# A change to a kernel

A Trainium2 kernel in raw Bass. Each change is traced through the code before it is run; then its result is given, and at the end why.

## The inputs

From the reference program:

~~~python
D_MODEL = 2048
BATCH = 1
SEQ = 256
DEPTH = 1
HEAD_DIM = 128
N_MIX_HEADS = D_MODEL // HEAD_DIM
NSA_HEADS = N_MIX_HEADS // 2
NSA_KV_GROUPS = 2
NSA_HPG = NSA_HEADS // NSA_KV_GROUPS
NSA_CMP_STRIDE = 16
NSA_CMP_LEN = 2 * NSA_CMP_STRIDE
NSA_SEL_BLOCK = 64
NSA_TOPN = 16
NSA_WINDOW = 512
NSA_FORCE_BONUS = 1.0e4
MOBA_HEADS = N_MIX_HEADS - NSA_HEADS
MOBA_BLOCK = 256
MOBA_TOPK = 3
Q_BLK = 64
MEM_LEN = 256
XA_HEADS = 4
XA_DIM = 128
PEER_HEADS = 8
PEER_NKEYS = 128
PEER_NEXPERTS = PEER_NKEYS * PEER_NKEYS
PEER_QDIM = 256
PEER_TOPK = 16
PEER_TOK_BLK = 128
DN_ALPHA = (2 * DEPTH) ** 0.25
DN_BETA = (8 * DEPTH) ** -0.25
LN_EPS = 1e-5
NSA_Q_COLS = NSA_HEADS * HEAD_DIM
NSA_KV_COLS = NSA_KV_GROUPS * HEAD_DIM
NSA_GATE_COLS = NSA_HEADS * 3
MOBA_COLS = MOBA_HEADS * HEAD_DIM
IN_SPLITS = [NSA_Q_COLS] + [NSA_KV_COLS] * 6 + [NSA_GATE_COLS] + [MOBA_COLS] * 3
IN_COLS = sum(IN_SPLITS)
kernel_name = 'nsa_moba_peer_deepnorm_hybrid'
def setup_inputs(seed: int = 0) -> dict:
    key = jax.random.key(seed)
    ks = jax.random.split(key, 24)
    nrm = lambda k, shape, s: jax.random.normal(k, shape, jnp.float32) * s
    L = DEPTH
    return {
        'x': nrm(ks[0], (BATCH, SEQ, D_MODEL), 1.0),
        'mem': nrm(ks[1], (BATCH, MEM_LEN, D_MODEL), 1.0),
        'w_in': nrm(ks[2], (L, D_MODEL, IN_COLS), D_MODEL ** -0.5),
        'cmp_pe_k': nrm(ks[3], (L, NSA_CMP_LEN, HEAD_DIM), 0.1),
        'cmp_w1_k': nrm(ks[4], (L, NSA_CMP_LEN, HEAD_DIM, HEAD_DIM), (NSA_CMP_LEN * HEAD_DIM) ** -0.5),
        'cmp_w2_k': nrm(ks[5], (L, HEAD_DIM, HEAD_DIM), HEAD_DIM ** -0.5),
        'cmp_pe_v': nrm(ks[6], (L, NSA_CMP_LEN, HEAD_DIM), 0.1),
        'cmp_w1_v': nrm(ks[7], (L, NSA_CMP_LEN, HEAD_DIM, HEAD_DIM), (NSA_CMP_LEN * HEAD_DIM) ** -0.5),
        'cmp_w2_v': nrm(ks[8], (L, HEAD_DIM, HEAD_DIM), HEAD_DIM ** -0.5),
        'w_out': nrm(ks[9], (L, NSA_Q_COLS + MOBA_COLS, D_MODEL), DN_BETA * (NSA_Q_COLS + MOBA_COLS) ** -0.5),
        'ln1_g': 1.0 + nrm(ks[10], (L, D_MODEL), 0.01),
        'ln1_b': nrm(ks[11], (L, D_MODEL), 0.01),
        'xa_wq': nrm(ks[12], (L, D_MODEL, XA_HEADS * XA_DIM), D_MODEL ** -0.5),
        'xa_wkv': nrm(ks[13], (L, D_MODEL, 2 * XA_HEADS * XA_DIM), D_MODEL ** -0.5),
        'xa_wo': nrm(ks[14], (L, XA_HEADS * XA_DIM, D_MODEL), DN_BETA * (XA_HEADS * XA_DIM) ** -0.5),
        'ln2_g': 1.0 + nrm(ks[15], (L, D_MODEL), 0.01),
        'ln2_b': nrm(ks[16], (L, D_MODEL), 0.01),
        'peer_wq': nrm(ks[17], (L, D_MODEL, PEER_HEADS * PEER_QDIM), D_MODEL ** -0.5),
        'peer_subkeys': nrm(ks[18], (L, PEER_HEADS, 2, PEER_NKEYS, PEER_QDIM // 2), (PEER_QDIM // 2) ** -0.5),
        'peer_u': nrm(ks[19], (L, PEER_NEXPERTS, D_MODEL), D_MODEL ** -0.5),
        'peer_v': nrm(ks[20], (L, PEER_NEXPERTS, D_MODEL), DN_BETA),
        'ln3_g': 1.0 + nrm(ks[21], (L, D_MODEL), 0.01),
        'ln3_b': nrm(ks[22], (L, D_MODEL), 0.01),
    }
def setup_inputs(seed=0):
    import zlib
    import numpy as np
    out = dict(_drawn_inputs(seed))
    spreads = {}
    factors = {'cmp_pe_k': 7.832, 'ln3_g': 5.529, 'ln3_b': 5.651}
    for name, (base, spread) in spreads.items():
        noise = np.random.default_rng([zlib.crc32(name.encode()), seed]).standard_normal(out[name].shape)
        drawn = base * np.exp(spread * noise) if base else spread * noise
        out[name] = __import__('jax').numpy.asarray(drawn.astype(out[name].dtype))
    for name, factor in factors.items():
        out[name] = (out[name] * factor).astype(out[name].dtype)
    return out
~~~

## The kernel

This version passes the check below. Parts that the changes do not touch are left out, as marked.

~~~python
from contextlib import ExitStack
import concourse.bass as bass
from concourse import mybir
F32 = mybir.dt.float32
F32R = mybir.dt.float32r
U32 = mybir.dt.uint32
ALU = mybir.AluOpType
ACT = mybir.ActivationFunctionType
AX_X = mybir.AxisListType.X
P = 128
T = 256
TT = T // P
D = 2048
KO = D // P
# ... lines 15 to 18 left out
N_CMP = T // CMP_STRIDE - 1
# ... lines 20 to 30 left out
S_V = 17
S_MQK = 29
S_WOUT = 45
S_XK = 61
S_XV = 65
S_XQ = 69
S_XO = 73
S_PQ = 77
S_U0 = 93
CHUNKS = 128
S_V0 = S_U0 + CHUNKS
N_SLOTS = S_V0 + CHUNKS
R = 4
# ... lines 44 to 58 stand in the diff
A_X = 4
A_MIX = A_X + 4
A_MEM = A_MIX + 4
A_H1 = A_MEM + 8
A_XO = A_H1 + XA_H
A_H2 = A_XO + 8
W1K_AT, W1V_AT = 5, 14
W_LO, W_PAIR, W_TWICE, W_COLS = 256, 384, 448, 512
UNITS = 24
DEEP = 3
HALF = CHUNKS // 2
RU = 6
RAW = 5
RH = 3
RW = 4
GROWS_AT = (16, 28)
GROWS_AFTER = (11, 22)
KEPT = 3
ENDING = CHUNKS - KEPT
QUAD = 4
# ... lines 79 to 102 stand in the diff
    return min(DENSE_Q, ((k - CHOICE_S + 1) * KO - 1) // STEPS + 1)
def chunks_ahead(n):
    return CHOICE_S + n * STEPS // KO
def v_places():
    places, uses, held = [], [0] * (RAW + len(GROWS_AT)), {}
    for u in range(CHUNKS):
        if u % RU < RAW:
            held[u % RU] = u - CHUNKS
            uses[u % RU] += 1
    for c in range(CHUNKS):
        grown = [RAW + i for i, at in enumerate(GROWS_AT) if c >= at]
        free = [b for b in grown if b not in held]
        b = free[0] if free else min(list(range(RAW)) + grown, key=held.get)
# ... lines 116 to 120 left out
class Steps:
    def __init__(self, eng, sem):
        self.eng, self.sem, self.n = eng, sem, 0
    def done(self, ins):
        ins.then_inc(self.sem, 1)
        self.n += 1
    def settle(self):
        self.eng.wait_ge(self.sem, self.n)
def build(nc, a):
    with ExitStack() as ctx:
        def sb(name, shape, dt=F32, c=ctx):
            return c.enter_context(nc.sbuf_tensor(name, shape, dt))
        def sem(name):
            return ctx.enter_context(nc.semaphore(name))
        bank = [ctx.enter_context(nc.psum_tensor(f"bank{i}", [P, 512], F32)) for i in range(8)]
        with ExitStack() as c0:
# ... lines 137 to 139 left out
            act_split = sb("act_split", [P, KO, 2, T], F32R, c0)
        with ExitStack() as c0:
            slots = sb("slots", [P, RU, 2048], c=c0)
            w_front = sb("w_front", [P, HALF, ND], c=c0)
            rows = sb("rows", [P, BUFS, D], c=c0)
            hrow = sb("hrow", [P, D], c=c0)
# ... lines 146 to 154 left out
        ident = sb("ident", [P, P])
# ... lines 156 to 159 left out
        with ExitStack() as c0:
            act_raw = sb("act_raw", [P, KO, T], c=c0)
        with ExitStack() as c0:
            CW = T + 16
            cmpT = sb("cmpT", [P, 4, CW], F32, c0)
            hidT = sb("hidT", [P, 2, 32], F32, c0)
            pe_raw = sb("pe_raw", [P, 2, CMP_LEN], F32, c0)
            w2 = sb("w2", [P, 2, P], F32, c0)
            quarters = sb("quarters", [P, 2, P], F32, c0)
            join = sb("join", [P, 32], F32, c0)
        with ExitStack() as c0:
            heads = sb("heads", [P, KO, T], c=c0)
        with ExitStack() as c0:
# ... lines 173 to 181 stand in the diff
        hres = sb("hres", [P, TT, D])
        with ExitStack() as c1:
            with ExitStack() as c2:
                sb("below_w1", [P, 12, T], c=c2)
                w1 = sb("w1", [P, 2, 2048], c=c2)
            qkT = sb("qkT", [P, 28, T], c=c1)
            vN = sb("vN", [P, TT, 1536], c=c1)
            dist = sb("dist", [P, 384], c=c1)
            distc = sb("distc", [P, TT, NSA_H, 16], c=c1)
            maskc = sb("maskc", [P, TT, NSA_H, 16], c=c1)
            pT = sb("pT", [P, 2, 384], c=c1)
            zc = sb("zc", [P, TT, NSA_H, 16], c=c1)
            pc = sb("pc", [P, TT, NSA_H, 16], c=c1)
# ... lines 195 to 210 left out
        with ExitStack() as c1:
            mem_raw = sb("mem_raw", [P, KO, T], c=c1)
            with ExitStack() as c2:
                pq_first = sb("pq_first", [P, 2, 2048], F32R, c2)
            with ExitStack() as c2:
# ... lines 216 to 225 left out
                eixf = sb("eixf", [P, PAIRS], c=c2)
                eix = sb("eix", [P, PAIRS], U32, c2)
# ... lines 228 to 236 left out
            xr = sb("xr", [P, XA_H, 2], c=c1)
            gb = sb("gb", [P, 2, D], c=c1)
        with ExitStack() as c2:
            sb("below_cross", [P, 15008], c=c2)
            bcross = sb("bcross", [P, 2, T], c=c2)
        with ExitStack() as c2:
            high_c = sb("high_c", [P, 2048], F32R, c2)
        h2T = sb("h2T", [P, KO, NU])
        iota_row = sb("iota_row", [P, P])
        eidx = sb("eidx", [P, GATHERS], U32)
        eidx_b = sb("eidx_b", [P, FIRST], U32)
        bpair = sb("bpair", [P, FIRST])
        gpair = sb("gpair", [P, GATHERS])
# ... lines 250 to 256 stand in the diff
        actT_hi, actT_lo = act_split[:, :, 0, :], act_split[:, :, 1, :]
        SQUARES = [P, PEER_H, TOPK, TOPK]
        def weights(k):
            return (w_front if k < HALF else w_back)[:, k % HALF, :]
        def raw_slot(c):
            b, _, n = PLACES[c]
            if b < RAW:
                return slots[:, b, :], x_part[b], n + 1
            return grown[:, b - RAW, :], grown_landed[b - RAW], n + 1
        def split(c):
            b = PLACES[c][0]
            lo = low_slots[:, b, :] if b < RAW else low_grown[:, b - RAW, :]
            return (high_a[:], high_b[:], high_c[:])[c % RH], lo
# ... lines 270 to 366 left out
        hrow_landed = sem("hrow_landed")
        eix_ready = sem("eix_ready")
        eidx_landed = sem("eidx_landed")
        gpair_landed = sem("gpair_landed")
        row_landed = [sem(f"row_landed{i}") for i in range(BUFS)]
        row_used = sem("row_used")
        wpair_gelu = sem("wpair_gelu")
        weights_psum = sem("weights_psum")
        bpair_gelu = sem("bpair_gelu")
        finished_ready = sem("finished_ready")
        weighted_ready = sem("weighted_ready")
# ... lines 378 to 380 left out
        hdram = nc.dram_tensor("h2_rows", (P, TT, D), F32, kind="Internal").ap()
        block = ctx.enter_context(nc.Block())
        @block.sync
        def _(sp):
# ... lines 385 to 406 left out
            for u in range(CHUNKS):
# ... lines 408 to 412 left out
            for c in range(CHUNKS):
# ... lines 414 to 416 left out
                elif before < 0:
                    sp.wait_ge(u_done, CHUNKS + before + 1)
# ... lines 419 to 422 left out
            for n, t in enumerate((1, 0)):
# ... lines 424 to 429 left out
        def _(pool):
            st = Steps(pool, pool_step)
            st.done(pool.memset(ident[:], 0.0))
# ... lines 433 to 438 left out
            st.done(pool.affine_select(out=ident[:], in_=ident[:], compare_op=ALU.not_equal, fill=1.0, base=0,
# ... lines 440 to 448 left out
            for h in range(NSA_H):
                pool.tensor_scalar(distc[:, :, h, :], distc[:, :, h, :], SLOPES[2 * h], None, ALU.mult).then_inc(consts, 1)
# ... lines 451 to 453 left out
            for u in range(UNITS):
                pool.wait_ge(r_ready, u + 1)
                for t, (c0, c1) in enumerate(((0, P), (P, 384))):
                    pool.tensor_scalar(z[:, u % DEEP, c0:c1], z[:, u % DEEP, c0:c1], rr[:, u % DEEP, t:t + 1], None,
                                       ALU.mult).then_inc(p_ready, 1)
            pool.wait_ge(act_lo, A_MIX)
            pool.dma_start(hres[:], a["x"]).then_inc(res_landed, 16)
            pool.dma_start(mem_raw[:], a["memT"]).then_inc(mem_landed, 16)
            for k in range(2):
                if k:
                    pool.wait_ge(ln_ready, 8)
                for j, name in enumerate((f"ln{k + 1}_g", f"ln{k + 1}_b")):
                    pool.dma_start(gb[:, j, :], a[name].partition_broadcast(P)).then_inc(gb_landed, 16)
            pool.wait_ge(ln_ready, 16)
            pool.wait_ge(slots_done, S_PQ + 1)
            pool.dma_start(subk[:], a["subkT"]).then_inc(subk_landed, 16)
            pool.iota(iota_row[:], [[1, P]], base=0, channel_multiplier=0, allow_small_or_imprecise_dtypes=True).then_inc(consts, 1)
# ... lines 471 to 487 stand in the diff
                if n == 2 * BUFS:
                    pool.wait_ge(pick_ready, TT)
                    for half in range(2):
# ... lines 491 to 499 stand in the diff
                    for half in range(2):
                        pool.dma_start(hrow[half * NS:(half + 1) * NS, :], hdram[NS:P, 1, :]).then_inc(hrow_landed, 16)
                if n == FIRST + 2 * GATHERS - 12:
                    pool.wait_ge(w_ready, HALF)
                    pool.dma_start(hend[:], hdram).then_inc(hend_landed, 16)
                    for j, name in enumerate(("ln3_g", "ln3_b")):
                        pool.dma_start(gb3[:, j, :], a[name].partition_broadcast(P)).then_inc(gb_landed, 16)
                table, k = (a["peer_u"], n - FIRST) if n < FIRST + GATHERS else (a["peer_v"], n - FIRST - GATHERS)
                pool.indirect_dma_start(rows[:, n % BUFS, :], None, table,
                                        bass.IndirectOffsetOnAxis(ap=eidx[:, k:k + 1], axis=0)).then_inc(row_landed[n % BUFS], 16)
        @block.tensor
        def _(pe):
            PASSES = ((0, 0), (0, 1), (1, 0))
            ring = (ring_hi, ring_lo)
            act = (actT_hi, actT_lo)
            def block_slot(s, n, lap=None, fresh=None, tiles=(0, KO)):
                if tiles[0] == 0 and s > 1:
                    pe.wait_ge(lo_ready, s + 1 if lap is None else lap + (s + 1))
                for k in range(*tiles):
# ... lines 519 to 528 left out
                    last = pe.matmul(bank[n % 2][:, 0:T], lo[:, k * P:(k + 1) * P], actT_hi[:, k, :], start=False,
                                     stop=(k == KO - 1), skip_group_check=True)
                if tiles[1] == KO:
                    last.then_inc(slots_done, 1)
            def row_slot(s, q, nq, outs, fresh=None):
# ... lines 534 to 537 left out
                for t in range(TT):
                    for j in range(4):
                        k = 4 * q + j
                        for n, (x, w) in enumerate(PASSES):
# ... lines 542 to 585 left out
            for t in range(TT):
                last = pe.transpose(bank[7][:, t * P:(t + 1) * P], gateT[:, t * P:(t + 1) * P], ident[:])
# ... lines 588 to 609 left out
            for t in range(TT):
                last = pe.transpose(bank[7][:, t * P:(t + 1) * P], pc[:, t].rearrange("p h n -> p (h n)"), ident[:])
# ... lines 612 to 618 left out
            def turn(u):
# ... lines 620 to 622 left out
                for i in range(3):
                    last = pe.transpose(bank[6 + u % 2][:, i * P:(i + 1) * P], z[:, u % DEEP, i * P:(i + 1) * P], ident[:])
# ... lines 625 to 676 left out
            def turn_residual(kq, banks, ready):
                pe.wait_ge(ln_ready, ready)
                for t in range(TT):
                    for i in range(4):
                        k = 4 * kq + i
                        last = pe.transpose(bank[banks[t]][:, i * P:(i + 1) * P], hres[:, t, k * P:(k + 1) * P], ident[:])
# ... lines 683 to 690 left out
            def turn_weights(h):
# ... lines 692 to 694 left out
                for kb in range(2):
                    for t in range(TT):
                        c = kb * T + t * P
                        last = pe.transpose(bank[6 + h % 2][:, c:c + P], xp[:, h, t * T + kb * P:t * T + kb * P + P], ident[:])
# ... lines 699 to 725 left out
            for t in range(TT):
                for j in range(NQ):
# ... lines 728 to 730 left out
                    for i in range(4):
                        for n, (x, w) in enumerate(PASSES):
# ... lines 733 to 736 left out
            def turn_half(t, q):
# ... lines 738 to 741 left out
                for i in range(4):
                    k = 4 * q + i
                    last = pe.transpose(bank[PQ_BANKS[t][q]][:, i * P:(i + 1) * P], hres[:, t, k * P:(k + 1) * P], ident[:])
                last.then_inc(ht_done, 1)
            def half_slot(t, q):
# ... lines 747 to 752 left out
                tokens = slice(t * P, (t + 1) * P)
                for k in range(4 * q, 4 * q + 4):
                    pe.matmul(out[:].rearrange("p (c t) -> p c t", c=2)[:, :, tokens], hi[:, k * P:(k + 1) * P],
                              act_split[:, k, :, tokens], start=(t == 0 and k == 0), stop=False, skip_group_check=True)
                    last = pe.matmul(out[:, tokens], lo[:, k * P:(k + 1) * P], actT_hi[:, k, tokens], start=False,
                                     stop=(k == KO - 1), skip_group_check=True)
# ... lines 759 to 781 left out
            def unit(k, tiles=(0, KO)):
                if tiles[0] == 0:
                    pe.wait_ge(tb_out, N_U + k - 1)
                    pe.wait_ge(x_part[k % RU], 16 * (k // RU + 1))
                for ko in range(*tiles):
                    last = pe.matmul(bank[(N_U + k) % 2][:, 0:NU], slots[:, k % RU, ko * P:(ko + 1) * P], h2T[:, ko, :],
                                     start=(ko == 0), stop=(ko == KO - 1))
                if tiles[1] == KO:
                    last.then_inc(u_done, 1)
            def quad(n):
                pe.wait_ge(oh1_ready, n + 1)
                pe.wait_ge(oh2_ready, n + 1)
                if n >= 4:
                    if n - 4 < DENSE_Q:
# ... lines 796 to 801 left out
                last.then_inc(g_mm, 1)
            for k in range(CHOICE_S - 1):
                unit(k)
            for t in range(TT):
                pe.wait_ge(pick_ready, t + 1)
                for c in range(3):
                    last = pe.transpose(bank[2 + t][:, c * P:(c + 1) * P], pick[:, t, c].rearrange("p h k -> p (h k)"), ident[:])
                last.then_inc(idx_psum, 1)
            unit(CHOICE_S - 1)
            for n in range(DENSE_Q):
                quad(n)
                for step in range(n * STEPS, (n + 1) * STEPS):
                    unit(CHOICE_S + step // KO, (step % KO, step % KO + 1))
# ... lines 815 to 825 stand in the diff
                rest = bank[C_BANK + j]
                pe.matmul(rest[:, :], w_split[:, c % RW, W_PAIR:W_PAIR + P], hi[:, cols], start=first, stop=False,
                          skip_group_check=True)
                return pe.matmul(rest[0:NS, :], w_split[:, c % RW, P:ND], lo[:, cols], start=False, stop=final,
                                 skip_group_check=True)
            def whole_products(c, j, first, final):
                hi, lo = split(c)
                cols = slice(j * 512, (j + 1) * 512)
                whole = bank[V_BANKS[j]]
                pe.matmul(whole[:, :], w_split[:, c % RW, 0:P], hi[:, cols], start=first, stop=False, skip_group_check=True)
                pe.matmul(whole[:, :], w_split[:, c % RW, W_LO:W_LO + P], hi[:, cols], start=False, stop=False,
                          skip_group_check=True)
                return pe.matmul(whole[:, :], w_split[:, c % RW, 0:P], lo[:, cols], start=False, stop=final,
# ... lines 839 to 841 left out
            for c in range(ENDING):
                pe.wait_ge(w_ready, c + 1)
                pe.wait_ge(split_lo, c + 1)
                for j in range(NQ):
                    if c == 0 and j == 2:
                        pe.wait_ge(tb_out, N_U + CHUNKS)
# ... lines 848 to 850 left out
            def folded(j):
                pe.wait_ge(c_out, j + 1)
                cols = slice(j * 512, (j + 1) * 512)
                pe.matmul(bank[C_BANK + j][:, :], fold[:, NS:NS + P], hrow[:, cols], start=True, stop=False)
                pe.matmul(bank[C_BANK + j][:, :], fold[:, 0:P], accC[:, cols], start=False, stop=True).then_inc(back_ready, 1)
            for c in range(ENDING, CHUNKS):
                pe.wait_ge(w_ready, c + 1)
                pe.wait_ge(split_lo, c + 1)
            for j in range(NQ):
                for c in range(ENDING, CHUNKS):
                    last = rest_products(c, j, False, c == CHUNKS - 1)
                last.then_inc(rest_done, 1)
            pe.wait_ge(row_used, FIRST + 2 * GATHERS)
            for j in range(NQ):
                folded(j)
            for j in range(NQ):
                for c in range(ENDING, CHUNKS):
                    last = whole_products(c, j, False, c == CHUNKS - 1)
                last.then_inc(v_bank, 1)
        @block.scalar
        def _(act):
# ... lines 872 to 890 left out
            def block_cross(s, n, scale=None):
# ... lines 892 to 894 left out
                if scale is None:
                    ins = act.copy(bcross[:, n % 2, :], bank[n % 2][:, T:2 * T])
                else:
                    ins = act.mul(bcross[:, n % 2, :], bank[n % 2][:, T:2 * T], scale)
                ins.then_inc(block_half, 1)
# ... lines 900 to 951 left out
            def exponentials(u):
                act.wait_ge(nm_ready, u + 1)
                for t, (c0, c1) in enumerate(((0, P), (P, 384))):
# ... lines 955 to 1052 left out
            def turned_whole(t, q):
                n = (P, NU - P)[t]
# ... lines 1055 to 1073 left out
            def gelu(k):
# ... lines 1075 to 1077 left out
                if n:
                    if k - TEMPS >= CHOICE_S:
                        act.wait_ge(chunk_out, k - TEMPS - CHOICE_S + 1)
                    ins = act.activation(ga[:, k % TEMPS, 0:n], out[:, 0:n], ACT.Gelu_apprx_tanh)
                if n < NU:
                    ins = act.activation(weights(k)[:, n:NU], out[:, n:NU], ACT.Gelu_apprx_tanh)
                ins.then_inc(tb_out, 1)
            for k in range(CHOICE_S):
                gelu(k)
                if k == CHOICE_S - 4:
                    for t in (1, 0):
                        act.wait_ge(tv_ready, TT - t)
                        act.activation(pick[:, t, 2], tv[:, t], ACT.Exp).then_inc(te_done, 1)
                if k == CHOICE_S - 2:
                    act.wait_ge(spilled, 16)
                    for t in range(TT):
                        act.wait_ge(idx_psum, t + 1)
                        act.copy(idxT[:, :, t * P:(t + 1) * P],
                                 bank[2 + t][:, 0:384].rearrange("p (c t) -> p c t", c=3)).then_inc(idx_out, 1)
            def quad_copy(n):
                act.wait_ge(g_mm, n + 1)
                d = chunks_ahead(n) if n < DENSE_Q else 0
                t4 = slice(n * QUAD, (n + 1) * QUAD)
# ... lines 1101 to 1107 stand in the diff
                for k in range(chunks_ahead(n), chunks_ahead(n + 1)):
                    gelu(k)
            def split_high(m):
                tile, landing, count = raw_slot(m)
                act.wait_ge(landing, 16 * count)
                if m == 0:
                    act.wait_ge(g_mm, QUADS)
                elif m < RH:
                    act.wait_ge(u_done, (0, CHUNKS - 2, CHUNKS)[m])
                else:
                    act.wait_ge(split_used, m - RH + 1)
                act.copy(split(m)[0], tile).then_inc(split_hi, 1)
            def w_high(c):
                if c >= RW:
                    act.wait_ge(split_used, c - RW + 1)
                act.copy(w_split[:, c % RW, W_TWICE:W_TWICE + NS], weights(c)[:, P:ND])
                act.copy(w_split[:, c % RW, 0:ND], weights(c)).then_inc(w_hi, 1)
            for k in range(QUADS_S, CHUNKS):
                if k == BGELU_AT:
                    act.wait_ge(row_used, FIRST)
                    act.activation(bpair[:], bpair[:], ACT.Gelu_apprx_tanh).then_inc(bpair_gelu, 1)
                if FINISH_AT <= k < FINISH_AT + QUADS - DENSE_Q:
                    quad_copy(DENSE_Q + k - FINISH_AT)
                gelu(k)
                if k == CHUNKS - 5:
                    act.wait_ge(quad_out, DENSE_Q)
                    for c in range(RH):
                        w_high(c)
                if k == CHUNKS - 2:
# ... lines 1137 to 1139 left out
            act.wait_ge(chunk_out, CHUNKS - CHOICE_S)
            for m in range(CHUNKS - RH):
                w_high(m + RH)
                split_high(m + RH)
                if m == WGELU_AT:
                    act.wait_ge(row_used, WGELU_ROW)
# ... lines 1146 to 1152 left out
        def _(dve):
# ... lines 1154 to 1162 left out
            def block_sum(n, dst, scale=1.0):
                dve.wait_ge(block_half, n + 1)
                dve.scalar_tensor_tensor(out=dst, in0=bank[n % 2][:, 0:T], scalar=scale, in1=bcross[:, n % 2, :], op0=ALU.mult,
                                         op1=ALU.add).then_inc(tb_out, 1)
# ... lines 1167 to 1184 left out
            dve.tensor_reduce(join[:], ident[:].rearrange("p (j n) -> p n j", j=4), AX_X, ALU.add).then_inc(join_ready, 1)
# ... lines 1186 to 1188 left out
            def blocks_sum(kv):
                dve.wait_ge(const_landed, 32)
                for g in range(GROUPS):
                    src = cmpT[:, 2 * kv + g, 0:CW]
                    windows = bass.AP(src.tensor, src.offset, [src.ap[0], [1, CMP_LEN], [CMP_STRIDE, 16]])
                    ins = dve.tensor_tensor(blocks[:, :, 16 * g:16 * g + 16], windows,
                                            pe_raw[:, kv, :].unsqueeze(2).broadcast_to([P, CMP_LEN, 16]), ALU.add)
                    st.done(ins)
# ... lines 1197 to 1210 left out
            for s in range(S_GATE, S_V + 5):
                low(s + AHEAD)
                if s == S_GATE:
# ... lines 1214 to 1217 left out
                    for h in range(NSA_H):
                        g = h // (NSA_H // GROUPS)
                        ins = dve.tensor_copy(hid_m[:, h, 16 * h:16 * h + N_CMP], hidT[:, 1, 16 * g:16 * g + N_CMP])
                    ins.then_inc(hidm_ready, 1)
            dve.wait_ge(gate_exp, 1)
            gflat = gates[:].rearrange("p t h b -> p (t h b)")
            st.done(dve.tensor_scalar(gflat, gflat, 1.0, None, ALU.add))
# ... lines 1225 to 1228 left out
            st.done(dve.tensor_tensor(zc[:].rearrange("p t h n -> p (t h n)"), bank[6][:, 0:256],
                                      distc[:].rearrange("p t h n -> p (t h n)"), ALU.add))
# ... lines 1231 to 1233 left out
            wide = lambda ap: th(ap).unsqueeze(2).broadcast_to([P, TT * NSA_H, 16])
            st.done(dve.tensor_reduce(th(mc), thn(zc), AX_X, ALU.max))
# ... lines 1236 to 1239 left out
            st.done(dve.tensor_tensor(thn(pc), thn(pc), thn(maskc), ALU.mult))
            st.settle()
            st.done(dve.tensor_reduce(th(dc), thn(pc), AX_X, ALU.add))
# ... lines 1243 to 1247 left out
            st.done(dve.tensor_tensor(th(mc), th(dc), gates[:, :, :, 0].rearrange("p t h -> p (t h)"), ALU.mult))
            st.settle()
            st.done(dve.tensor_tensor(thn(pc), thn(pc), wide(mc), ALU.mult))
# ... lines 1251 to 1255 left out
            def biased(u):
# ... lines 1257 to 1261 left out
                dve.scalar_tensor_tensor(out=z[:, u % DEEP, :], in0=dist[:], scalar=slope, in1=bank[4 + u % 2][:, 0:384],
                                         op0=ALU.mult, op1=ALU.add).then_inc(z_done, 1)
                dve.wait_ge(z_done, u + 1)
                for t, (c0, c1) in enumerate(((0, P), (P, 384))):
                    ins = dve.tensor_reduce(nm[:, u % DEEP, t:t + 1], z[:, u % DEEP, c0:c1], AX_X, ALU.max, negate=True)
                ins.then_inc(nm_ready, 1)
            def normed(u):
# ... lines 1269 to 1272 left out
                ins = dve.reciprocal(rr[:, u % DEEP, :], rs[:, u % DEEP, :])
                if h < NSA_H:
                    st.done(ins)
                    st.settle()
                    ins = dve.tensor_tensor(rr[:, u % DEEP, :], rr[:, u % DEEP, :], gates[:, :, h, 1 + u % 3], ALU.mult)
                ins.then_inc(r_ready, 1)
# ... lines 1279 to 1295 left out
            def add_rows(s, bank0, j, scale, nb, stat):
                for t in range(TT):
                    h = hres[:, t, j * 512:(j + 1) * 512]
                    dve.scalar_tensor_tensor(out=h, in0=h, scalar=scale, in1=bank[bank0 + t][:, :], op0=ALU.mult,
                                             op1=ALU.add).then_inc(dve_nb, 1)
# ... lines 1301 to 1304 left out
            def norm(gains, n, meanwhile=()):
# ... lines 1306 to 1310 left out
                st.done(dve.tensor_scalar(rstd[:], mv2[:, :, 1], EPS, None, ALU.add))
# ... lines 1312 to 1317 left out
                for j in range(NQ + 1):
# ... lines 1319 to 1321 left out
                    if j < NQ:
                        c = slice(j * 512, (j + 1) * 512)
                        for t in range(TT):
                            st.done(dve.scalar_tensor_tensor(out=hres[:, t, c], in0=hres[:, t, c], scalar=mv2[:, t, 0:1],
                                                             in1=gains[:, 0, c], op0=ALU.subtract, op1=ALU.mult))
                    if j:
                        c = slice((j - 1) * 512, j * 512)
                        dve.wait_ge(dve_step, marked)
                        for t in range(TT):
                            dve.scalar_tensor_tensor(out=hres[:, t, c], in0=hres[:, t, c], scalar=rstd[:, t:t + 1],
                                                     in1=gains[:, 1, c], op0=ALU.mult, op1=ALU.add).then_inc(ln_ready, 1)
                    if spare and j in (0, 2):
                        spare.pop(0)()
            def add_folded(j):
                h = hend[:, 1, j * 512:(j + 1) * 512]
                dve.wait_ge(back_ready, j + 1)
                dve.scalar_tensor_tensor(out=h, in0=h, scalar=ALPHA, in1=bank[C_BANK + j][:, :], op0=ALU.mult,
                                         op1=ALU.add).then_inc(dve_nb, 1)
# ... lines 1340 to 1347 left out
            for n, k in enumerate(HEAD_QUARTERS):
# ... lines 1349 to 1375 left out
            def cross_max(h):
                dve.wait_ge(xs_ready, h + 1)
                st.done(dve.tensor_reduce(xm[:, h, :], bank[2 + h][:].rearrange("p (t k) -> p t k", t=TT), AX_X, ALU.max))
                st.settle()
                dve.tensor_scalar(xm[:, h, :], xm[:, h, :], -SCALE, None, ALU.mult).then_inc(xm_ready, 1)
# ... lines 1381 to 1385 left out
            def cross_norm(h):
# ... lines 1387 to 1389 left out
                for t in range(TT):
                    dve.tensor_scalar(xp[:, h, t * T:(t + 1) * T], xp[:, h, t * T:(t + 1) * T], xr[:, h, t:t + 1], None,
                                      ALU.mult).then_inc(xp_ready, 1)
# ... lines 1393 to 1401 left out
            def add_half(t, j):
                dve.wait_ge(slots_done if t else xo_first, S_XO + j + 1 if t else j + 1)
                h = hres[:, t, j * 512:(j + 1) * 512]
                dve.scalar_tensor_tensor(out=h, in0=h, scalar=ALPHA, in1=bank[XO_BANKS[t][j]][:, :], op0=ALU.mult,
                                         op1=ALU.add).then_inc(dve_nb, 1)
                dve.wait_ge(dve_nb, 8 + 4 * t + j + 1)
                st.done(dve.bn_stats(stats[:, t, j, :], h))
            def half_variance(t):
# ... lines 1410 to 1412 left out
                st.done(dve.tensor_scalar(rstd[:, t:t + 1], mv2[:, t, 1:2], EPS, None, ALU.add))
                st.settle()
                dve.reciprocal(rstd[:, t:t + 1], rstd[:, t:t + 1]).then_inc(var_ready, 1)
            def centred(t, j, gains, res=hres):
                h = res[:, t, j * 512:(j + 1) * 512]
                st.done(dve.scalar_tensor_tensor(out=h, in0=h, scalar=mv2[:, t, 0:1], in1=gains[:, 0, j * 512:(j + 1) * 512],
                                                 op0=ALU.subtract, op1=ALU.mult))
                return st.n
            def scaled(t, j, gains, mark, turn, res=hres):
# ... lines 1422 to 1424 left out
                dve.scalar_tensor_tensor(out=h, in0=h, scalar=rstd[:, t:t + 1], in1=gains[:, 1, j * 512:(j + 1) * 512],
                                         op0=ALU.mult, op1=ALU.add).then_inc(ln_ready, 1)
# ... lines 1427 to 1467 left out
                    st.done(dve.max(top(b, 0), values(b)))
                st.settle()
                for b in range(n):
                    st.done(dve.max_index(index(b, 0), top(b, 0), values(b)))
                for b in range(n):
                    st.done(dve.match_replace(values(b), top(b, 0), values(b), TAKEN))
                st.settle()
                for b in range(n):
                    st.done(dve.max(top(b, 1), values(b)))
                st.settle()
                for b in range(n):
                    st.done(dve.max_index(index(b, 1), top(b, 1), values(b)))
                st.settle()
# ... lines 1481 to 1489 stand in the diff
                    dve.tensor_tensor(wpair[:], wpair[:], gpair[:], ALU.mult).then_inc(wpair_ready, 1)
                    dve.wait_ge(wpair_ready, 1)
                    dve.wait_ge(row_used, FIRST + GATHERS)
                dve.wait_ge(row_landed[b], 16 * (n // BUFS + 1))
                if n < FIRST + GATHERS:
                    to = bpair[:, n:n + 1] if n < FIRST else apair[:, k:k + 1]
                    ins = dve.scalar_tensor_tensor(out=rows[:, b, :], in0=rows[:, b, :], scalar=1.0, in1=hrow[:], op0=ALU.mult,
                                                   op1=ALU.mult, accum_out=to)
                elif n == FIRST + GATHERS:
                    ins = dve.tensor_scalar(hrow[:], rows[:, b, :], wpair[:, k:k + 1], None, ALU.mult)
                else:
                    dve.wait_ge(row_used, n)
                    ins = dve.scalar_tensor_tensor(out=hrow[:], in0=rows[:, b, :], scalar=wpair[:, k:k + 1], in1=hrow[:],
                                                   op0=ALU.mult, op1=ALU.add)
                ins.then_inc(row_used, 1)
            seen = 0
            def gathers(upto):
                nonlocal seen
                while seen < min(upto, FIRST + 2 * GATHERS):
                    gathered(seen)
                    seen += 1
            for t in (1, 0):
# ... lines 1512 to 1521 left out
                st.done(dve.tensor_tensor(cand[:, :, 0:top, :].rearrange("p h r c -> p h (r c)"), backs,
                                          fronts[:, :, 0:1].broadcast_to([P, PEER_H, TOPK]), ALU.add))
                st.done(dve.tensor_tensor(cand[:, :, top:RUNS - 1, :], fronts[:, :, 1:RUN].unsqueeze(3).broadcast_to(most),
                                          backs[:, :, 0:RUN].unsqueeze(2).broadcast_to(most), ALU.add))
                st.done(dve.tensor_tensor(cand[:, :, RUNS - 1, :], fronts[:, :, RUN:TOPK],
                                          backs[:, :, 0:1].broadcast_to([P, PEER_H, RUN]), ALU.add))
# ... lines 1528 to 1540 left out
                st.done(dve.scalar_tensor_tensor(out=rank[:, 0], in0=run, scalar=float(RUNS - 1), in1=col, op0=ALU.is_ge,
                                                 op1=ALU.mult))
                st.done(dve.tensor_scalar(rank[:, 1], run, 1.0, float(RUN), ALU.is_equal, ALU.mult))
# ... lines 1544 to 1547 left out
                st.done(dve.tensor_tensor(rank[:, 0], rank[:, 0], run, ALU.add))
                st.done(dve.tensor_tensor(rank[:, 1], rank[:, 1], col, ALU.add))
                spread = lambda ap: ap.unsqueeze(2).broadcast_to([P, PEER_H, TOPK])
# ... lines 1551 to 1553 left out
                count = iota_row[:, 0:TOPK].unsqueeze(1).unsqueeze(1).broadcast_to(SQUARES)
                dve.wait_ge(consts, NSA_H + 1)
                for c in range(2):
                    st.done(dve.tensor_tensor(hot, tjf[:, c].unsqueeze(3).broadcast_to(SQUARES), count, ALU.is_equal))
                    st.settle()
                    st.done(dve.tensor_tensor(hot, hot, indices[:, :, c, :].unsqueeze(2).broadcast_to(SQUARES), ALU.mult))
                    st.settle()
                    st.done(dve.tensor_reduce(pick[:, t, c].rearrange("p h k -> p (h k)"),
                                              hot.rearrange("p h i j -> p (h i) j"), AX_X, ALU.add))
# ... lines 1563 to 1565 left out
                if t == 1:
                    flat = lambda c: pick[:, 1, c].rearrange("p h k -> p (h k)")
                    st.done(dve.scalar_tensor_tensor(out=eixf[:], in0=flat(0), scalar=float(NKEYS), in1=flat(1), op0=ALU.mult,
                                                     op1=ALU.add))
                    st.settle()
                    dve.tensor_copy(eix[:], eixf[:]).then_inc(eix_ready, 1)
            dve.wait_ge(te_done, TT)
            for t in range(TT):
                st.done(dve.tensor_reduce(gsum[:, t], pick[:, t, 2], AX_X, ALU.add))
            st.settle()
            st.done(dve.reciprocal(gsum[:], gsum[:]))
            st.settle()
            for t in range(TT):
                dve.tensor_tensor(pick[:, t, 2], pick[:, t, 2], spread(gsum[:, t]), ALU.mult).then_inc(pick_ready, 1)
            st.done(dve.memset(fold[:, NS:P], 0.0))
# ... lines 1581 to 1588 stand in the diff
                if n >= HOTS:
                    dve.wait_ge(g_mm, n - HOTS + 1)
                for j in range(QUAD):
                    tok = n * QUAD + j
                    ins = dve.tensor_scalar(oh1[:, n % HOTS, j, :], iota_row[:], idxT[:, 0, tok:tok + 1], idxT[:, 2, tok:tok + 1],
                                            ALU.is_equal, ALU.mult)
                ins.then_inc(oh1_ready, 1)
                dve.tensor_tensor(oh2[:, n % HOTS], iota_row[:].unsqueeze(1).broadcast_to([P, QUAD, P]),
                                  idxT[:, 1, n * QUAD:(n + 1) * QUAD].unsqueeze(2).broadcast_to([P, QUAD, P]),
                                  ALU.is_equal).then_inc(oh2_ready, 1)
            def quad_gates(n):
                dve.wait_ge(quad_copied, n + 1)
                dve.wait_ge(tb_out, N_U + chunks_ahead(n))
                w = w_front[:, 0:chunks_ahead(n), n * QUAD:(n + 1) * QUAD]
                dve.tensor_tensor(w, bank[4 + n % 4][:].rearrange("p (t k) -> p k t", t=QUAD)[:, 0:chunks_ahead(n), :], w,
                                  ALU.mult).then_inc(quad_out, 1)
            def chunk_gates(k):
                n = QUAD * quads_ahead(k)
                dve.wait_ge(tb_out, N_U + k + 1)
                dve.tensor_tensor(weights(k)[:, 0:n], ga[:, k % TEMPS, 0:n], weights(k)[:, 0:n], ALU.mult).then_inc(chunk_out, 1)
            for n in range(DENSE_Q):
# ... lines 1610 to 1616 left out
            quad_gates(DENSE_Q - 1)
# ... lines 1618 to 1620 left out
                dve.tensor_tensor(lo, raw_slot(m)[0], hi.bitcast(F32), ALU.subtract).then_inc(split_lo, 1)
            def w_low(c):
                dve.wait_ge(w_hi, c + 1)
                w = w_split[:, c % RW, :]
                dve.tensor_tensor(w[:, W_LO:W_LO + ND], weights(c), w[:, 0:ND].bitcast(F32), ALU.subtract).then_inc(w_ready, 1)
            def finishing(n):
                if n == 0:
                    dve.wait_ge(weights_psum, 1)
                    dve.tensor_tensor(idxT[:, 2, NU:ND], idxT[:, 2, NU:ND], bank[2][:, 0:NB], ALU.mult).then_inc(finished_ready, 1)
                    dve.wait_ge(finished_ready, 1)
                one_hots(DENSE_Q + n)
            late = chunks_ahead(DENSE_Q - 2)
            for k in range(QUADS_S, CHUNKS):
# ... lines 1634 to 1641 stand in the diff
                    chunk_gates(late)
                    late += 1
                gathers(in_units(k))
                if k == CHUNKS - 3:
                    dve.wait_ge(quad_copied, QUADS)
                    for c in range(RH):
                        w_low(c)
            split_low(0)
            chunk_gates(CHUNKS - 1)
            for m in range(1, RH):
                split_low(m)
            for m in range(CHUNKS - RH):
                w_low(m + RH)
# ... lines 1655 to 1663 left out
            def add_whole(j):
                dve.wait_ge(v_bank, j + 1)
                h = hend[:, 0, j * 512:(j + 1) * 512]
                dve.scalar_tensor_tensor(out=h, in0=h, scalar=ALPHA, in1=bank[V_BANKS[j]][:, :], op0=ALU.mult,
                                         op1=ALU.add).then_inc(whole_out, 1)
# ... lines 1669 to 1695 left out
def lay_out(x):
    import numpy as np
    f = {k: np.asarray(v) for k, v in x.items()}
    def columns(w):
        n = w.shape[1] // P
        return w.reshape(KO, P, n, P).transpose(2, 1, 0, 3).reshape(n, P, KO * P)
    def rows(w):
        q, n = w.shape[0] // 512, w.shape[1] // 512
# ... lines 1704 to 1710 left out
    stream[S_GATE].reshape(P, KO, P)[:, :, 0:24] = c["gl"].reshape(KO, P, 24).transpose(1, 0, 2)
# ... lines 1712 to 1722 left out
    stream[S_U0:S_V0] = f["peer_u"][0].reshape(CHUNKS, P, KO, P).transpose(0, 3, 2, 1).reshape(CHUNKS, P, 2048)
    stream[S_V0:] = f["peer_v"][0].reshape(CHUNKS, P, D)
    pe = np.ascontiguousarray(np.stack([f["cmp_pe_k"][0].T, f["cmp_pe_v"][0].T], axis=1))
    turned = lambda z: np.ascontiguousarray(z[0].T.reshape(KO, P, T).transpose(1, 0, 2))
# ... lines 1727 to 1739 left out
def kernel(**inputs):
# ... lines 1741 to 1744 left out
    aps = {n: nc.dram_tensor(f"in_{n}", v.shape, F32, kind="ExternalInput").ap() for n, v in arrays.items()}
# ... lines 1746 to 1749 left out
~~~

## The check

Each version is built for the chip and then run in the instruction-level simulator with its race detector on. The run must end, and the outputs must be finite and agree with the reference within bounds. A version can fail by a data race, a semaphore race, a deadlock, NaN or inf, wrong values, a read of memory that it has not written, or a refusal by the build. The simulator fills memory that was never written with NaN and refuses most reads of bytes that still belong to an earlier tile.

## Change 1, to the kernel above

~~~diff
--- before.py
+++ after.py
@@ -44,15 +44,17 @@
 AHEAD = R - 1
 ND = 192
 NS = T - ND
-NU = 160
+NU = 144
 NB = ND - NU
 PAIRS = PEER_H * TOPK
 RUN = 8
 RUNS = TOPK // RUN + RUN
 CANDS = RUNS * RUN
 GATHERS = PAIRS * NS // P
-SHARES = P // NB
-FIRST = PAIRS // SHARES
+CLASSES = (32, 16)
+SETS = [PAIRS * tokens // P for tokens in CLASSES]
+FIRST = sum(SETS)
+PIECES = [P // tokens for tokens in CLASSES]
 BUFS = 3
 N_NQ, N_GATE, N_MQK, N_XK, N_XQ, N_PQ, N_U = 8, 16, 17, 33, 37, 41, 57
 B_KS, B_KW, B_NQ, B_MQ = 0, 2, 4, 12
@@ -79,24 +81,28 @@
 HOTS = 3
 DENSE_Q = NU // QUAD
 QUADS = ND // QUAD
-CHOICE_S = 22
+CHOICE_S = 27
 STEPS = 12
 QUADS_S = CHOICE_S + DENSE_Q * STEPS // KO
 TEMPS = 3
-BGELU_AT, TURN_AT, FINISH_AT = 58, 62, 66
-WGELU_AT = 28
-IN_CHOICE, IN_U, IN_V = 4, 44, GATHERS * 2
+BGELU_AT, TURN_AT, FINISH_AT = 88, 91, 94
+WGELU_AT = 44
+IN_CHOICE, IN_QUADS, IN_U = 4, 28, 76
 WGELU_ROW = FIRST + GATHERS
 def in_quads(n):
-    return IN_CHOICE + (FIRST - IN_CHOICE) * (n + 1) // DENSE_Q
+    return IN_CHOICE + (IN_QUADS - IN_CHOICE) * (n + 1) // DENSE_Q
 def in_units(k):
-    return FIRST + IN_U * (k + 1 - QUADS_S) // (CHUNKS - QUADS_S)
+    return IN_QUADS + (IN_U - IN_QUADS) * (k + 1 - QUADS_S) // (CHUNKS - QUADS_S)
 def in_chunks(m):
     rest = FIRST + 2 * GATHERS - in_units(CHUNKS - 1)
     done = in_units(CHUNKS - 1) + min(rest, rest * (m + 1) // (ENDING - 4))
-    if done > WGELU_ROW and m < WGELU_AT + 4:
+    if done > WGELU_ROW and m < WGELU_AT + 2:
         return WGELU_ROW
     return done
+def first_token(c):
+    return NU - P + sum(CLASSES[:c])
+def first_set(c):
+    return sum(SETS[:c])
 def quads_ahead(k):
     if k < CHOICE_S:
         return 0
@@ -173,9 +179,7 @@
             oh1 = sb("oh1", [P, HOTS, QUAD, P], c=c0)
             oh2 = sb("oh2", [P, HOTS, QUAD, P], c=c0)
             idxT = sb("idxT", [P, 3, T], c=c0)
-            spread_w = sb("spread_w", [P, SHARES, FIRST], c=c0)
-            share = sb("share", [P, SHARES], c=c0)
-            take = sb("take", [P, NB], c=c0)
+            spread_w = sb("spread_w", [P, len(CLASSES), P], c=c0)
         with ExitStack() as c0:
             w_split = sb("w_split", [P, RW, W_COLS], F32R, c0)
             high_a = sb("high_a", [P, 2048], F32R, c0)
@@ -250,7 +254,10 @@
         apair = sb("apair", [P, GATHERS])
         wpair = sb("wpair", [P, GATHERS])
         fold = sb("fold", [P, NS + P])
+        share = sb("share", [P, sum(PIECES)])
+        take = sb("take", [P, NB])
         ga = sb("ga", [P, TEMPS, NU])
+        sb("fill_back", [P, (3 * 160 + 16 * 160 + 2 * 32 - (3 * NU + 16 * NU + 2 * FIRST + sum(PIECES) + NB))])
         with ExitStack() as c2:
             accC = sb("accC", [P, D], c=c2)
         w_back = sb("w_back", [P, HALF, ND])
@@ -471,17 +478,24 @@
             pool.dma_start(hdram, hres[:]).then_inc(spilled, 16)
             pool.wait_ge(slots_done, S_U0)
             pool.wait_ge(spilled, 16)
-            for e in range(SHARES):
-                pool.dma_start(hrow[e * NB:(e + 1) * NB, :], hdram[NU - P:NS, 1, :]).then_inc(hrow_landed, 16)
+            def class_rows(c):
+                n, at = CLASSES[c], first_token(c)
+                for e in range(PIECES[c]):
+                    pool.dma_start(hrow[e * n:(e + 1) * n, :], hdram[at:at + n, 1, :]).then_inc(hrow_landed, 16)
+            def class_indices(c):
+                n, at, s = CLASSES[c], first_token(c), first_set(c)
+                for e in range(PIECES[c]):
+                    pool.dma_start(eidx_b[e * n:(e + 1) * n, s:s + SETS[c]],
+                                   eix[at:at + n, e * SETS[c]:(e + 1) * SETS[c]]).then_inc(eidx_landed, 16)
+            class_rows(0)
             pool.wait_ge(eix_ready, 1)
-            for e in range(SHARES):
-                pool.dma_start(eidx_b[e * NB:(e + 1) * NB, :],
-                               eix[NU - P:NS, e * FIRST:(e + 1) * FIRST]).then_inc(eidx_landed, 16)
-            pool.wait_ge(eidx_landed, 16 * SHARES)
+            class_indices(0)
+            pool.wait_ge(eidx_landed, 16 * PIECES[0])
             for n in range(FIRST):
                 if n >= BUFS:
                     pool.wait_ge(row_used, n - BUFS + 1)
                 if n == BUFS:
+                    class_indices(1)
                     for half in range(2):
                         pool.dma_start(eidx[half * NS:(half + 1) * NS, :],
                                        eix[NS:P, half * GATHERS:(half + 1) * GATHERS]).then_inc(eidx_landed, 16)
@@ -491,9 +505,13 @@
                         pool.dma_start(gpair[half * NS:(half + 1) * NS, :],
                                        pick[NS:P, 1, 2].rearrange("p h k -> p (h k)")[:, half * GATHERS:(half + 1) * GATHERS]
                                        ).then_inc(gpair_landed, 16)
+                if n == SETS[0]:
+                    pool.wait_ge(eidx_landed, 16 * sum(PIECES) + 32)
+                if n == SETS[0] + BUFS - 1:
+                    class_rows(1)
                 pool.indirect_dma_start(rows[:, n % BUFS, :], None, a["peer_u"],
                                         bass.IndirectOffsetOnAxis(ap=eidx_b[:, n:n + 1], axis=0)).then_inc(row_landed[n % BUFS], 16)
-            pool.wait_ge(eidx_landed, 16 * SHARES + 32)
+            pool.wait_ge(eidx_landed, 16 * sum(PIECES) + 32)
             for n in range(FIRST, FIRST + 2 * GATHERS):
                 pool.wait_ge(row_used, n - BUFS + 1)
                 if n == FIRST + BUFS - 1:
@@ -815,11 +833,13 @@
             for k in range(QUADS_S, CHUNKS):
                 if k == TURN_AT:
                     pe.wait_ge(weighted_ready, 1)
-                    pe.matmul(bank[2][:, 0:NB], spread_w[:].rearrange("p e f -> p (e f)"), take[:], start=True,
-                              stop=True).then_inc(weights_psum, 1)
+                    for c, n in enumerate(CLASSES):
+                        at = sum(CLASSES[:c])
+                        last = pe.matmul(bank[2][:, at:at + n], spread_w[:, c, :], take[:, at:at + n], start=True, stop=True)
+                    last.then_inc(weights_psum, 1)
                 if FINISH_AT <= k < FINISH_AT + QUADS - DENSE_Q:
                     quad(DENSE_Q + k - FINISH_AT)
-                unit(k)
+                unit(k, (DENSE_Q * STEPS % KO if k == QUADS_S else 0, KO))
             def rest_products(c, j, first, final):
                 hi, lo = split(c)
                 cols = slice(j * 512, (j + 1) * 512)
@@ -1101,7 +1121,7 @@
                 gate = bank[4 + n % 4][:].rearrange("p (t k) -> p k t", t=QUAD)
                 act.copy(w_front[:, d:HALF, t4], gate[:, d:HALF, :])
                 act.copy(w_back[:, :, t4], gate[:, HALF:CHUNKS, :]).then_inc(quad_copied, 1)
-            act.wait_ge(eidx_landed, 16 * SHARES + 32)
+            act.wait_ge(eidx_landed, 16 * sum(PIECES) + 32)
             act.wait_ge(gpair_landed, 32)
             for n in range(DENSE_Q):
                 quad_copy(n)
@@ -1481,9 +1501,11 @@
             def gathered(n):
                 b, k = n % BUFS, (n - FIRST) % GATHERS
                 if n == 0:
-                    dve.wait_ge(hrow_landed, 16 * SHARES)
+                    dve.wait_ge(hrow_landed, 16 * PIECES[0])
+                if n == SETS[0]:
+                    dve.wait_ge(hrow_landed, 16 * sum(PIECES))
                 if n == FIRST:
-                    dve.wait_ge(hrow_landed, 16 * SHARES + 32)
+                    dve.wait_ge(hrow_landed, 16 * sum(PIECES) + 32)
                 if n == FIRST + GATHERS:
                     dve.wait_ge(wpair_gelu, 1)
                     dve.wait_ge(gpair_landed, 32)
@@ -1581,8 +1603,10 @@
             for c in (0, P):
                 st.done(dve.tensor_tensor(fold[:, c:c + NS], ident[:, 0:NS], ident[:, NS:P], ALU.add))
             dve.wait_ge(spilled, 16)
-            st.done(dve.tensor_reduce(share[:], ident[:].rearrange("p (e b) -> p e b", e=SHARES), AX_X, ALU.add))
-            st.done(dve.tensor_reduce(take[:], ident[:].rearrange("p (e b) -> p b e", e=SHARES), AX_X, ALU.add))
+            for c, n in enumerate(CLASSES):
+                e, at = sum(PIECES[:c]), sum(CLASSES[:c])
+                st.done(dve.tensor_reduce(share[:, e:e + PIECES[c]], ident[:].rearrange("p (e b) -> p e b", b=n), AX_X, ALU.add))
+                st.done(dve.tensor_reduce(take[:, at:at + n], ident[:].rearrange("p (e b) -> p b e", b=n), AX_X, ALU.add))
             gathers(IN_CHOICE)
             dve.wait_ge(idx_out, 2)
             def one_hots(n):
@@ -1634,8 +1658,12 @@
                 if k == BGELU_AT + 1:
                     st.settle()
                     dve.wait_ge(bpair_gelu, 1)
-                    dve.tensor_tensor(spread_w[:], share[:].unsqueeze(2).broadcast_to([P, SHARES, FIRST]),
-                                      bpair[:].unsqueeze(1).broadcast_to([P, SHARES, FIRST]), ALU.mult).then_inc(weighted_ready, 1)
+                    for c in range(len(CLASSES)):
+                        e, s, shape = sum(PIECES[:c]), first_set(c), [P, PIECES[c], SETS[c]]
+                        ins = dve.tensor_tensor(spread_w[:, c, :].rearrange("p (e f) -> p e f", e=PIECES[c]),
+                                                share[:, e:e + PIECES[c]].unsqueeze(2).broadcast_to(shape),
+                                                bpair[:, s:s + SETS[c]].unsqueeze(1).broadcast_to(shape), ALU.mult)
+                    ins.then_inc(weighted_ready, 1)
                 if FINISH_AT - 1 <= k < FINISH_AT - 1 + QUADS - DENSE_Q:
                     finishing(k - (FINISH_AT - 1))
                 while late < k:
~~~

### Trace

1. Hunks in order.
   - Constants: `NU` 160→144, so `NB` = 48. `CLASSES=(32,16)`, `SETS=[32,16]`, `FIRST=48`, `PIECES=[4,8]`.
   - Schedule: `DENSE_Q`=36, `CHOICE_S`=27, `QUADS_S`=27+432//16=54, new `BGELU_AT`/`TURN_AT`/`FINISH_AT`/`WGELU_AT`, `in_quads`, `in_units`, `in_chunks`, helpers `first_token`, `first_set`.
   - SBUF: `spread_w` is [P,2,128]; `share`, `take` move behind `fold`; `fill_back` is added.
   - Pool: `class_rows`, `class_indices`, with `hrow_landed`, `eidx_landed`, `hrow`, `eidx_b`.
   - PE: two matmuls into `bank[2]`; `unit` gets a tiles argument.
   - ACT and DVE: new wait counts, two-class `share`/`take`, two-class `spread_w`.

2. Space and overlays, in floats per partition. The scope of `oh1` closes just before `hres`, so it lies over the 4096 of `hres`. New sum: 3·4·128 + 3·4·128 + 3·256 + 256 = 1536+1536+768+256 = 4096. It fits exactly.
   From `h2T` to `w_back`, old: 2560+128+64+32+32+3·64+192+480 = 3680. New: 2304+128+64+48+48+192+192+12+48+432 = 3468, and `fill_back` = 3104−2892 = 212, giving 3680. `w_back` and `accC` keep their start, apart from any rounding of the 48-byte `share`, which the lines do not show.

3. Does a shortened `h2T` expose a neighbour to `high_c`? `high_c` takes 2048 from the same start, and `h2T` is still 2304, so `iota_row` is clear of it. Its first write, m = 2, waits `u_done` for `CHUNKS`, after every read of `h2T`. `share` and `take` now sit at 2976 to 3036, over the old `mem_raw`, whose use ended with the cross attention. `dve.wait_ge(spilled, 16)` still stands before they are written.

4. `spread_w` at 3840..4096 lies under `high_a` (2048..4096). `split_high(0)` waits `g_mm` for `QUADS`; the reading matmul stands at k=91, ahead of `quad(36)` in PE order, and the Trainium skill (tensor engine) states that matmuls complete in program order. `w_split` covers `oh1` and part of `oh2`: ACT first writes it at k=123, after `quad_copy(47)` at k=105 has waited `g_mm` ≥ 48. Closed.

5. Index DMAs. `class_indices(0)`: 4 DMAs, 64 counts; Pool waits 64 before it issues any more, so no other increment can meet that wait. At n=3 `class_indices(1)` adds 8 DMAs and `eidx` adds 2: total 64+128+32 = 224, the value of `16 * sum(PIECES) + 32`. At n=32 Pool waits 224 before column 32 of `eidx_b` is used. Gathers 3..31 read columns 3..31 while 32..47 are being written: disjoint.
   Source ranges: `eix[48:64, e*16:(e+1)*16]`, e=7 ends at 128. `eix` may lie under `w_back`; ACT waits the same 224 before `quad_copy(0)`.

6. Can ACT wait for ever on those? n=3 needs `row_used` 1, and the `gpair` DMAs at n=6 need `row_used` 4 and `pick_ready` 2. DVE runs `gathers(IN_CHOICE)`, which is 4, after `pick_ready` and before `idx_out`. Exactly enough.

7. `hrow`. `class_rows(0)`: tile-1 rows 16..48 four times; count 64. Class 1 overwrites `hrow`, so is it issued while gather products 0..31 still read? It is issued at n=34, after `pool.wait_ge(row_used, 32)`; `row_used` 32 means products 0..31 finished. DVE `gathered(32)` waits 16·12=192, reached only by these 8 DMAs. Pool reaches n=34 without product 32 (n=33 needs 31), so no cycle. The later `hrow` load at n=50 follows `row_used` 48, making 224 at `n == FIRST`. No early increment can satisfy the 64 or 192 waits.

8. Choice phase. PE runs units 0..25, needing only gelus up to 23 (`tb_out` N_U+24). ACT stops after `gelu(23)` for `tv_ready`, then gelus 24 and 25, then `idx_psum`. PE has issued unit 25 before waiting on `pick_ready`; DVE gets `te_done` from ACT. No cycle. Weights 19..25 are now written earlier against the choice; `w_front` belongs to the second base scope and `eixf` to one above `hres`. Some tensors that share their space are in left-out lines.

9. Quad boundary. chunk 27: `quads_ahead`=15//12+1=2. chunk 40: 223//12+1=19. chunk 53: 431//12+1=36, so n=144=`NU` and the second activation is skipped. `chunks_ahead(0)`=27, `chunks_ahead(35)`=53, `chunks_ahead(36)`=54. Chunk k goes through `ga` exactly for quads n < ceil(16(k−26)/12), and `quad_gates` takes the others; the split is complementary. `late` starts at 27+408//16=52. The tiles argument at k=54 is 432%16 = 0, so `unit(54)` does all tiles, waits and increments included. The loop body of lines 1610 to 1616 is left out.

10. Late phase. `in_units(k)` reaches 48 when 48(k−53)//74 ≥ 20, at k=84. ACT at k=88 waits `row_used` 48; its own `gelu(87)` needs chunk 84's gates, done by DVE at k=85. DVE at k=89 waits `bpair_gelu`, given at ACT k=88. PE at k=91 waits `weighted_ready` from there. DVE at k=93 runs `finishing(0)` on `weights_psum`, issued before `unit(91)`. `one_hots(36)` then precedes `quad(36)` at k=94. Last: DVE k=104 builds hot 47 and waits `g_mm` 45, which PE issues at k=102. All closed, and quads 36..47 fill columns 144..191.

11. Values of the regather. `share[p,e]`=1 if p//n==e; `take[p,b]`=1 if p%n==b. The matmul gives out[e·S+f, b] = bpair[e·n+b, s+f], matching `class_indices`. Tokens: class 0 is 144..175, class 1 is 176..191, landing in columns 0..31 and 32..47, which meet `idxT[:, 2, NU:ND]` in order.
   Does the second `start=True` destroy the first? The Trainium skill (PSUM) says it clears bits over the bank, not data; no matmul accumulates onto columns 0..31, so they survive. Only the last of each instruction pair increments. On PE completion is in order; on DVE the queue is strict FIFO and both instructions write separate halves, with the reader on PE behind the second. `st.settle()` covers `share` and `take`.

12. V phase. `rest`=176−76=100. m=43: 76+4400//121=112. m=44 and 45 are held at `WGELU_ROW`=112; m=46 gives 76+38=114. ACT waits `row_used` 112 at m=44, met by DVE's m=43 work, before gather product 112 needs `wpair_gelu`. The `hend` load comes at n=164 and waits `w_ready` 64 (DVE m=60); DVE wants row 164 near m=107. m=120 reaches all 176, which PE awaits.

13. Nothing found fails. The riskiest new access is the class-1 overwrite of `hrow`, closed by `pool.wait_ge(row_used, n - BUFS + 1)` at n=34 and the DVE wait for `16 * sum(PIECES)`. The remaining risk is in what is not printed (the DVE quad loop, overlays of the base scope, allocator rounding). The forecast is that the version passes.

Verdict before the run: it passes the check (chance of passing: 86 in 100).

### Result

The version passed the check. It also gave the right result on a Trainium2 chip.

## Why change 1 passed

A near version deadlocked:

~~~text
DeadlockException: Deadlock detected!
simulate(): machine quiescent with 13 timeline(s) still parked — deadlock:
  Core 0: ACT waits for DVE, DVE waits for ACT.
  Core 0: ACT is stuck at I-12188 (Activation, kernel.py:1166): row_used (Sem216) is 111 and must be >= 112. DVE I-14901 (TensorScalarPtr, kernel.py:1518) would add 1, but comes 2 instructions after I-14897, where DVE is stuck; 64 more instructions would add to it.
  Core 0: DVE is stuck at I-14897 (TensorTensor, kernel.py:1649): w_hi (Sem192) is 46 and must be >= 47. ACT I-12191 (TensorCopy, kernel.py:1144) would add 1, but comes 2 instructions after I-12188, where ACT is stuck; 81 more instructions would add to it.
[cut]
~~~

From that version to this one:

~~~diff
--- before.py
+++ after.py
@@ -87,5 +87,5 @@
 TEMPS = 3
 BGELU_AT, TURN_AT, FINISH_AT = 88, 91, 94
-WGELU_AT = 42
+WGELU_AT = 44
 IN_CHOICE, IN_QUADS, IN_U = 4, 28, 76
 WGELU_ROW = FIRST + GATHERS
@@ -840,5 +840,5 @@
                 if FINISH_AT <= k < FINISH_AT + QUADS - DENSE_Q:
                     quad(DENSE_Q + k - FINISH_AT)
-                unit(k)
+                unit(k, (DENSE_Q * STEPS % KO if k == QUADS_S else 0, KO))
             def rest_products(c, j, first, final):
                 hi, lo = split(c)
~~~

It could break most easily in the last loop. ACT stops at `if m == WGELU_AT:` on `act.wait_ge(row_used, WGELU_ROW)`, and `WGELU_ROW` rose to 48 + 64 = 112. DVE must reach 112 products with only the high halves that ACT issued before that wait, because `w_low(m + RH)` waits `w_hi` for m + 4.

With `WGELU_AT = 44`, ACT has issued `w_high(47)`, so `w_hi` can reach 48. DVE can then finish m = 43, where `in_chunks` gives 76 + 4400 // 121 = 112.

With 42, ACT stops after `w_high(45)`, so `w_hi` stays at 46. DVE finishes m = 42 with 76 + 4300 // 121 = 111 products, then `w_low(46)` needs 47. The message shows these values: `row_used` 111 against 112 in I-12188, and `w_hi` 46 against 47 in I-14897. The remaining increments agree: 65 to 176 and 82 to 128.

The `unit` edit is inert, since 36 · 12 % 16 is 0. The deciding rule comes from the code: each engine's count must be reachable before its partner's wait. The message confirms it.

The trace in hindsight. The forecast was right. Step 12 decided it: it computed 112 at m=43 and set that against ACT's wait at m=44, though step 13 ranked the `hrow` overwrite as riskier. The pass settles step 2's doubt about allocator rounding, step 8's about unseen overlays and step 9's about the unseen DVE quad loop. Step 12 also leans on a left-out call that uses `in_chunks`; the near version's count of 111 bears it out.

To carry over. When a change moves work between phases or raises the count that one engine awaits in mid-loop, compute the partner's count at the last iteration it can finish with what the waiting engine has already issued, and compare it with the threshold; one short is a deadlock.
